# A change to a kernel

A Trainium2 kernel in raw Bass. Each change is traced through the code before it is run; then its result is given, and at the end why.

## The inputs

From the reference program:

~~~python
D_MODEL = 1024
BATCH = 1
SEQ = 256
DEPTH = 2
MEM_LEN = 256
N_EVEN = (DEPTH + 1) // 2
N_ODD = DEPTH // 2
EPS = 1e-6
NEG_BIG = -1e30
TINY = 1e-30
HGRN_HEADS = 4
HGRN_DK = 128
HGRN_DV = 128
HGRN_WIDTH = HGRN_HEADS * HGRN_DK
HGRN_CHUNK = 64
CONV_CH = D_MODEL - HGRN_WIDTH
CONV_WIDTH = 31
EVEN_IN = 4 * HGRN_WIDTH + 2 * CONV_CH
DA_HEADS = 8
DA_HEAD_DIM = 64
DA_VDIM = 2 * DA_HEAD_DIM
ODD_IN = 3 * DA_HEADS * 2 * DA_HEAD_DIM
Q_BLOCK = 128
REL_BUCKETS = 32
REL_MAX_DIST = 128
XA_HEADS = 4
XA_HEAD_DIM = D_MODEL // XA_HEADS
N_GROUPS = 4
EXPERTS_PER_GROUP = 4
N_EXPERTS = N_GROUPS * EXPERTS_PER_GROUP
TOP_K = 2
EXPERT_FF = 512
kernel_name = "hybrid_hgrn2_conv_diffattn_hmoe"
_drawn_inputs = setup_inputs
def setup_inputs(seed: int = 0) -> dict:
    key = jax.random.key(seed)
    ks = iter(jax.random.split(key, 40))
    nrm = lambda shape, scale: jax.random.normal(next(ks), shape, jnp.float32) * scale
    gain = lambda shape: 1.0 + nrm(shape, 0.05)
    D = D_MODEL
    return {
        "x": nrm((BATCH, SEQ, D), 1.0),
        "mem": nrm((BATCH, MEM_LEN, D), 1.0),
        "rel_bias": nrm((REL_BUCKETS, DA_HEADS), 0.5),
        "mem_norm_g": gain((D,)),
        "final_norm_g": gain((D,)),
        "hgrn_lb": nrm((N_EVEN, HGRN_WIDTH), 0.5),
        "norm_mix_g": gain((DEPTH, D)),
        "norm_xattn_g": gain((DEPTH, D)),
        "norm_ffn_g": gain((DEPTH, D)),
        "even_w_in": nrm((N_EVEN, D, EVEN_IN), D ** -0.5),
        "even_w_out": nrm((N_EVEN, HGRN_HEADS * HGRN_DV + CONV_CH, D), (HGRN_HEADS * HGRN_DV + CONV_CH) ** -0.5),
        "hgrn_norm_g": gain((N_EVEN, HGRN_DV)),
        "conv_dw": nrm((N_EVEN, CONV_WIDTH, CONV_CH), CONV_WIDTH ** -0.5),
        "conv_db": nrm((N_EVEN, CONV_CH), 0.02),
        "conv_ln_g": gain((N_EVEN, CONV_CH)),
        "conv_ln_b": nrm((N_EVEN, CONV_CH), 0.02),
        "odd_w_qkv": nrm((N_ODD, D, ODD_IN), D ** -0.5),
        "odd_w_out": nrm((N_ODD, DA_HEADS * DA_VDIM, D), (DA_HEADS * DA_VDIM) ** -0.5),
        "lam_q1": nrm((N_ODD, DA_HEAD_DIM), 0.1),
        "lam_k1": nrm((N_ODD, DA_HEAD_DIM), 0.1),
        "lam_q2": nrm((N_ODD, DA_HEAD_DIM), 0.1),
        "lam_k2": nrm((N_ODD, DA_HEAD_DIM), 0.1),
        "subln_g": gain((N_ODD, DA_VDIM)),
        "xa_wq": nrm((DEPTH, D, D), D ** -0.5),
        "xa_wkv": nrm((DEPTH, D, 2 * D), D ** -0.5),
        "xa_wo": nrm((DEPTH, D, D), D ** -0.5),
        "moe_w_grp": nrm((DEPTH, D, N_GROUPS), D ** -0.5),
        "moe_b_grp": nrm((DEPTH, N_GROUPS), 0.01),
        "moe_w_exp": nrm((DEPTH, D, N_EXPERTS), D ** -0.5),
        "moe_b_exp": nrm((DEPTH, N_EXPERTS), 0.01),
        "moe_w1": nrm((DEPTH, N_EXPERTS, D, EXPERT_FF), D ** -0.5),
        "moe_w3": nrm((DEPTH, N_EXPERTS, D, EXPERT_FF), D ** -0.5),
        "moe_w2": nrm((DEPTH, N_EXPERTS, EXPERT_FF, D), EXPERT_FF ** -0.5),
    }
def setup_inputs(seed=0):
    import zlib
    import numpy as np
    out = dict(_drawn_inputs(seed))
    spreads = {}
    factors = {'moe_b_grp': 3.312, 'moe_b_exp': 8.0}
    for name, (base, spread) in spreads.items():
        noise = np.random.default_rng([zlib.crc32(name.encode()), seed]).standard_normal(out[name].shape)
        drawn = base * np.exp(spread * noise) if base else spread * noise
        out[name] = __import__('jax').numpy.asarray(drawn.astype(out[name].dtype))
    for name, factor in factors.items():
        out[name] = (out[name] * factor).astype(out[name].dtype)
    return out
~~~

## The kernel

This version passes the check below. Parts that the changes do not touch are left out, as marked.

~~~python
import math
from contextlib import ExitStack
import numpy as np
import concourse.bass as bass
from concourse import mybir
F32 = mybir.dt.float32
I32 = mybir.dt.int32
R32 = mybir.dt.float32r
ALU = mybir.AluOpType
ACT = mybir.ActivationFunctionType
AX = mybir.AxisListType
P = 128
D, S, M = 1024, 256, 256
KD = D // P
# ... lines 15 to 33 left out
RELS = 32
LEVELS = 7
# ... lines 36 to 46 left out
MIXC = (LEVELS + 1) * P + HH * CONVW
EARLY = 256 + DH + BW
def t5_onehot():
    rel = 2 * P - 1 - np.arange(BW)
    n = np.maximum(rel, 0)
    half = RELS // 2
    nf = np.maximum(n, 1).astype(np.float32)
    large = half + (np.log(nf / half) / np.float32(math.log(128 / half)) * half).astype(np.int32)
    bucket = np.where(n < half, n, np.clip(large, 0, RELS - 1))
# ... lines 56 to 60 left out
def shape_constants():
# ... lines 62 to 68 left out
    for lev in range(1, LEVELS + 1):
        m = 2 ** (lev - 1)
# ... lines 71 to 74 left out
class Own:
# ... lines 76 to 79 left out
    def inc(self, ins, sem):
        self.n[sem.name] = self.n.get(sem.name, 0) + 1
        ins.then_inc(sem, 1)
        self.last = (sem, self.value(sem))
    def wait(self, back=0):
        self.eng.wait_ge(self.last[0], self.last[1] - back)
# ... lines 86 to 93 left out
def build(nc, a, out):
    ctx = ExitStack()
    with ctx:
# ... lines 97 to 100 left out
        def in_place_of(name, at, shape):
            return nc.alloc_sbuf_tensor_at(f"{name}_{at}_r", [P, *shape], R32, offset=offsets[name] + 4 * at)
# ... lines 103 to 108 left out
        memT = sb("memT", [P, KD, M])
        kmem = sb("kmem", [P, KD, M])
        vmem = sb("vmem", [P, TB, D])
        AR = 13432
        arena = sb("arena", [P, AR])
# ... lines 114 to 126 left out
        masks = mixc[:, 0:(LEVELS + 1) * P].rearrange("p (l t) -> p l t", t=P)
        dwT = mixc[:, (LEVELS + 1) * P:].rearrange("p (c j) -> p c j", j=CONVW)
# ... lines 129 to 149 left out
        pieces = {True: (in_place_of("kmem", 0, [PIECES, 512]), in_place_of("vmem", 0, [PIECES, 512])),
                  False: (in_place_of("arena", 1024, [PIECES, 512]), in_place_of("arena", 3072, [PIECES, 512]))}
        fgate = carve(0, [1024])
        logf = carve(1024, [1024])
        bcum = carve(2048, [1024])
        qh = carve(3072, [1024])
        kh = carve(4096, [1024])
# ... lines 157 to 160 left out
        Ebuf = [carve(1024, [1024]), carve(0, [1024])]
        Qt = [carve(9336, [1024]), carve(10360, [1024])]
        Kt = [carve(11384, [1024]), carve(12408, [1024])]
        scanmask = xs[:, 0, :]
# ... lines 165 to 206 left out
        r1 = [carve(7292 + 2 * i, [TB, 1]) for i in range(10)]
        gate = carve(7312, [TB, NE])
        rank = carve(7344, [TB, NE + 2])
        nx = carve(7382, [NE])
        cumx = carve(7414, [NE + 1])
        zeros = carve(7432, [512])
        fgain = carve(8192, [D])
        def bank(b):
            return ps[:, b, :]
        def pair(pj):
            b = 2 * (pj % 2)
# ... lines 218 to 224 stand in the diff
            lev_done lev_read cross_done cross_read o_done o_read o_sq oms_ready ort_ready on_ready
            ot_done ct_done cv_ready cr_ready cn_ready cb_done
            xsc_done xmax_ready xexp_ready xp_ready xpt_done xpt_read xo_done
            dsc_done dsc_read dmax_ready dexp_ready da_ready dat_done dat_read do_done do_read
            rl_done rexp_in rexp_ready member_ready rank_done table_ready
            psel_ready g_done hsel_used hsel_ready h_done sil_ready hid_ready t_done hturn_ready pturn_ready scatter_done y_done ysb_ready
            expert_done w13_free y_out
# ... lines 232 to 238 stand in the diff
         lev_done, lev_read, cross_done, cross_read, o_done, o_read, o_sq, oms_ready, ort_ready, on_ready,
         ot_done, ct_done, cv_ready, cr_ready, cn_ready, cb_done,
         xsc_done, xmax_ready, xexp_ready, xp_ready, xpt_done, xpt_read, xo_done,
         dsc_done, dsc_read, dmax_ready, dexp_ready, da_ready, dat_done, dat_read, do_done, do_read,
         rl_done, rexp_in, rexp_ready, member_ready, rank_done, table_ready,
         psel_ready, g_done, hsel_used, hsel_ready, h_done, sil_ready, hid_ready, t_done, hturn_ready, pturn_ready, scatter_done, y_done, ysb_ready,
         expert_done, w13_free, y_out,
         xp, xg, xh, xH, xsil, xhid, xT, xt, xY, xy, xdone, xstep) = (q[n] for n in names)
        XSTEPS = 4
        def col_unit(w, c, by_row):
# ... lines 249 to 269 left out
        def read_count(L, u):
            mine = [v for v in range(u + 1) if (v in DVE_UNITS) == (u in DVE_UNITS)]
            per = len(DVE_UNITS) if u in DVE_UNITS else PROJ - len(DVE_UNITS)
            return (proj_read_dve if u in DVE_UNITS else proj_read_act), L * per + len(mine)
# ... lines 274 to 276 left out
        def wait_source(eng, n, blk):
            if n == N_MIX0:
                eng.wait_ge(x_in, 16)
            elif n == N_MEM:
                eng.wait_ge(mem_in, 16)
            elif n in (N_XA0, N_FFN0, N_XA1, N_FFN1):
# ... lines 283 to 285 left out
        def norm_buffers(n):
            if n == N_MEM:
                return kmem[:, :, :].rearrange("p a b -> p (a b)").rearrange("p (b d) -> p b d", b=TB), vmem, memT
# ... lines 289 to 299 left out
        def wait_piece_used(eng, L, u, k):
# ... lines 301 to 303 left out
            if n < 0:
                return
            if k == KD - 1:
                L_, i_ = divmod(n, len(SPLIT))
                eng.wait_ge(proj_done, L_ * PROJ + SPLIT[i_] + 1)
            else:
                eng.wait_ge(piece_used, n * (KD - 1) + k + 1)
        def turn_lo(L, t_):
            return hTlo[L == 0 and t_ == T_MIX]
        def norm_turn(n):
# ... lines 314 to 320 stand in the diff
            sp.dma_start(x[:, :, :], a["x"][0].rearrange("(b p) d -> p b d", p=P)).then_inc(x_in, 16)
            sp.wait_ge(small_in, 16)
            for L in range(DEPTH):
                for u in range(PROJ):
                    if u >= SLOTS:
                        sp.wait_ge(proj_done, L * PROJ + u - SLOTS + 1)
                    elif L > 0:
                        e = NE - 2 + u // EU
                        if u % EU == EU - 1:
                            sp.wait_ge(expert_done, (L - 1) * EX_DONE + e + 2)
# ... lines 331 to 347 left out
                for j in range(2):
                    for r in range(EU):
                        sp.wait_ge(proj_done, L * PROJ + PROJ - SLOTS + EU * j + r + 1)
                        load_expert(j, j, r)
                with sp.Fori(1, NE // 2) as it:
                    for j in range(2):
                        for r in range(EU):
                            if r == 0:
                                sp.wait_ge(w13_free, it * 2 + (L * NE + j - 1))
                            elif r == 2:
                                sp.wait_ge(expert_done, it * 2 + (L * EX_DONE + j))
                            load_expert(it * 2 + j, j, r)
            for b in range(TB):
                sp.wait_ge(y_out, b + 1)
                sp.dma_start(out[0].rearrange("(b p) d -> p b d", p=P)[:, b, :], xs[:, b, :]).then_inc(out_done, 16)
            sp.wait_ge(out_done, 32)
        @block.gpsimd
# ... lines 365 to 370 stand in the diff
                        n, hi, lo = piece(L, u, k)
                        pool.wait_ge(piece_hi, n + 1)
# ... lines 373 to 382 stand in the diff
            own = Own(act)
            act.dma_start(small[:, :], a["small"]).then_inc(small_in, 16)
            act.dma_start(early, a["early"]).then_inc(early_in, 16)
            act.wait_ge(small_in, 16)
            act.dma_start(norm_buffers(N_MEM)[0], a["mem"][0].rearrange("(b p) d -> p b d", p=P)).then_inc(mem_in, 16)
            act.dma_start(mixc[:, :], a["mixc"]).then_inc(mixc_in, 16)
            act.wait_ge(t5_row, 1)
            own.inc(s.activation(t5stage, bank(4)[0:DH, 0:BW], ACT.Copy), t5_read)
            own.wait()
            act.dma_start(bias_dram.ap(), t5stage).then_inc(t5_stored, 16)
# ... lines 393 to 397 left out
            def norm(n):
                src, dst, _ = norm_buffers(n)
# ... lines 400 to 406 left out
            def split(L, u, half):
                for k in range(4 * half, 4 * half + 4):
                    n, hi, _ = piece(L, u, k)
# ... lines 410 to 412 left out
                    own.inc(s.activation(hi, ring[:, slot(L, u), k * 512:(k + 1) * 512], ACT.Copy), piece_hi)
            def turn_hi(src, b, scale=1.0):
                own.inc(s.activation(hThi[:, 2 * b:2 * b + 2, :], src, ACT.Copy, scale=scale), hi_ready)
            def norm_T(n):
                if norm_turn(n) is not None:
                    for k in range(KD):
                        if k % 2 == 0:
                            act.wait_ge(tr_done, 4 * n + k // 2 + 1)
                        own.inc(s.activation(hThi[:, k, :], bank(4 + k // 2)[:, (k % 2) * S:(k % 2 + 1) * S],
                                             ACT.Copy, scale=gains[:, n, k:k + 1]), hi_ready if k % 2 else act_step)
# ... lines 423 to 426 left out
                    own.inc(s.activation(norm_buffers(n)[2][:, k, :], bank(4 + k // 2)[:, (k % 2) * S:(k % 2 + 1) * S],
                                         ACT.Copy, scale=gains[:, n, k:k + 1]), hT_act)
            def read_unit(L, u, dst, func=ACT.Copy):
                act.wait_ge(proj_done, L * PROJ + u + 1)
                own.inc(s.activation(dst, pair(L * PROJ + u), func), proj_read_act)
            def read_unit_T(L, u, dst, func=ACT.Copy):
                act.wait_ge(proj_done, L * PROJ + u + 1)
                own.inc(s.activation(dst, pair(L * PROJ + u).rearrange("p a (f t) -> p (a f) t", f=2), func),
                        proj_read_act)
            def flat(v):
# ... lines 437 to 443 stand in the diff
                read_unit(0, 0, flat(cacc[:, :, :].rearrange("p a b -> p (a b)")), ACT.Sigmoid)
                norm_T(N_MEM)
                split(0, 1, 1)
                act.wait_ge(tr_done, 4 * (N_MEM + 1))
                split(0, 2, 0)
                read_unit_T(0, 1, upad[:, :, PAD:])
                constants()
                split(0, 2, 1)
                split(0, 3, 0)
                read_unit(0, 2, flat(fgate), ACT.Sigmoid)
                split(0, 3, 1)
                split(0, 4, 0)
                read_unit(0, 3, flat(qh), ACT.Silu)
                act.wait_ge(f_ready, 1)
                own.inc(s.activation(lntmp, lntmp, ACT.Ln), act_step)
                own.inc(s.activation(logf, logf, ACT.Ln), ln_ready)
                split(0, 4, 1)
                split(0, 5, 0)
                read_unit(0, 4, vh[:, :, :])
                split(0, 5, 1)
                level_exp(1)
# ... lines 465 to 484 stand in the diff
                for b in range(2):
                    turn_hi(bank(6 + b).rearrange("p (f t) -> p f t", f=2), b, vecs[:, R_HG:R_HG + 1])
                act.wait_ge(cv_ready, 1)
                own.inc(s.activation(crt, cve, ACT.Sqrt), cr_ready)
                for c in range(HH):
                    if c % 2 == 0:
                        act.wait_ge(cb_done, c // 2 + 1)
                    own.inc(s.activation(csilu[:, c, :], bank(4 + c // 2)[:, (c % 2) * S:(c % 2 + 1) * S], ACT.Silu,
                                         bias=vecs[:, R_LNB + c:R_LNB + c + 1],
                                         scale=vecs[:, R_LNG + c:R_LNG + c + 1]), cs_ready)
# ... lines 495 to 503 left out
            def read_memory(u):
                if u < 8:
                    read_unit_T(1, u, kmem[:, 4 * (u - 6):4 * (u - 5), :])
                else:
                    read_unit(1, u, vmem[:, :, 512 * (u - 8):512 * (u - 7)])
            def mixer1():
                act.wait_ge(t5_stored, 16)
                act.dma_start(biasrev, bass.AP(bias_dram, 0, [[1, P], [BW, DH], [1, 2 * P]])).then_inc(t5_in, 16)
                for u in range(4):
                    split(1, u, 1)
                    split(1, u + 1, 0)
                    act.wait_ge(proj_done, PROJ + u + 1)
                    dst = (qd if u < 2 else kd)[:, 4 * (u % 2):4 * (u % 2) + 4, :]
                    own.inc(s.activation(dst, pair(PROJ + u).rearrange("p a (f t) -> p (a f) t", f=2), ACT.Copy,
                                         scale=0.125 if u < 2 else 1.0), proj_read_act)
# ... lines 519 to 522 left out
                read_unit(1, 4, vd[:, :, 0:512])
                split(1, 5, 1)
                read_unit(1, 5, vd[:, :, 512:1024])
# ... lines 526 to 556 left out
            def cross_attention(L):
                split(L, 12, 1)
                split(L, 13, 0)
                read_unit_T(L, 12, qx[:, 0:4, :])
                split(L, 13, 1)
                read_unit_T(L, 13, qx[:, 4:8, :])
# ... lines 563 to 580 left out
            def moe(L):
                if L == DEPTH - 1:
                    act.dma_start(fgain, a["final_norm_g"].unsqueeze(0).broadcast_to([P, D])).then_inc(fgain_in, 16)
# ... lines 584 to 589 left out
                per = {sil_ready: 2, act_step: 2, ysb_ready: 2}
                with act.Fori(0, NE // 2) as it:
                    own.enter(it, per)
                    for j in range(2):
# ... lines 594 to 596 left out
                        own.inc(s.activation(ysb[j][0:64, :], bank(5)[0:64, :], ACT.Copy), act_step)
# ... lines 598 to 628 left out
        def _(dve):
            v = nc.vector
            own = Own(dve)
            def step(ins, sem_=None):
                own.inc(ins, dve_step if sem_ is None else sem_)
                own.wait()
            def constants():
                lbv = vecs[:, R_LB:R_LB + 4]
                dve.wait_ge(small_in, 16)
                step(v.tensor_tensor(lbz, lbv, lbv, ALU.subtract), lb_zero)
                dve.wait_ge(early_in, 16)
                for i in range(2):
                    own.inc(v.tensor_tensor_reduce(lamrow[:, 2 * i, :], lamrow[:, 2 * i, :], lamrow[:, 2 * i + 1, :],
                                                   1.0, 0.0, ALU.mult, ALU.add, lam2[:, i:i + 1]), lam_dot)
# ... lines 643 to 645 left out
                step(v.tensor_tensor(lb, lbp, lbp, ALU.subtract))
                step(v.tensor_scalar(oml, lb, -1.0, 1.0, ALU.mult, ALU.add))
                step(v.tensor_scalar(sub, vecs[:, R_SUB:R_SUB + 1], 1.0 - LAM_INIT, None, ALU.mult))
                dve.wait_ge(lam_exp, 1)
                step(v.tensor_tensor(lamd, lamexp[:, 1:2], lamexp[:, 0:1], ALU.subtract))
                step(v.memset(lamv[:, 0:2], 1.0))
                for i in range(2):
                    step(v.tensor_scalar(lamv[:, 2 + i:3 + i], lamd, LAM_INIT, None, ALU.subtract))
            def norm(n):
                src, dst, _ = norm_buffers(n)
                wait_source(dve, n, 1)
                step(v.tensor_tensor_reduce(dst[:, 1, :], src[:, 1, :], src[:, 1, :], 1.0, 0.0, ALU.mult, ALU.add,
                                            ss[:, 1:2]))
                dve.wait_ge(sq_act, n + 1)
                own.inc(v.tensor_scalar(ms, ss, 1.0 / D, EPS, ALU.mult, ALU.add), ms_ready)
# ... lines 661 to 663 left out
            def turn_lo_part(L, t_, b, src, gain=None, waits=True):
                if waits:
                    dve.wait_ge(hi_ready, 4 * (4 * L + t_) + b + 1)
                for k in range(2):
                    lo, hi = turn_lo(L, t_)[:, 2 * b + k, :], hThi[:, 2 * b + k, :].bitcast(F32)
                    done = lo_ready if k else dve_step
                    if gain is None:
                        own.inc(v.tensor_tensor(lo, src[:, k * S:(k + 1) * S], hi, ALU.subtract), done)
                    else:
                        own.inc(v.scalar_tensor_tensor(out=lo, in0=src[:, k * S:(k + 1) * S], scalar=gain(k), in1=hi,
                                                       op0=ALU.mult, op1=ALU.subtract), done)
            def norm_T(n):
# ... lines 676 to 685 left out
                own.wait()
            def add_unit(L, u):
                h = (u % 2) * 512
                dve.wait_ge(proj_done, L * PROJ + u + 1)
                step(v.tensor_tensor(x[:, :, h:h + 512], x[:, :, h:h + 512], pair(L * PROJ + u), ALU.add), proj_read_dve)
            def head_norm(o, osq, nh, blocks):
                n = nh * TB
                dve.wait_ge(o_sq, blocks)
                step(v.tensor_reduce(oss[:, 0:n], osq.rearrange("p b (h c) -> p (b h) c", c=P), AX.X, ALU.add))
                own.inc(v.tensor_scalar(oms[:, 0:n], oss[:, 0:n], 1.0 / P, EPS, ALU.mult, ALU.add), oms_ready)
                dve.wait_ge(ort_ready, blocks)
                step(v.reciprocal(ors[:, 0:n], ort[:, 0:n]))
            def forget():
                wait_read(dve, 0, 2)
                for h in range(HH):
                    own.inc(v.tensor_scalar(fgate[:, h * S:(h + 1) * S], fgate[:, h * S:(h + 1) * S],
                                            oml[:, h:h + 1], lb[:, h:h + 1], ALU.mult, ALU.add), dve_step)
                own.wait()
                step(v.tensor_scalar(lntmp, fgate, 1e-30, LN_SPLIT, ALU.max, ALU.mult))
                own.inc(v.tensor_scalar(logf, fgate, 1.0 / LN_SPLIT, None, ALU.max), dve_step)
                step(v.tensor_scalar(lntmp, lntmp, 1.0, None, ALU.min), f_ready)
                own.inc(v.tensor_scalar(kh, fgate, -1.0, 1.0, ALU.mult, ALU.add), k_ready)
                step(v.memset(scanmask, 1.0))
# ... lines 709 to 740 stand in the diff
                    mk = masks[:, lev:lev + 1, :].to_broadcast([P, 8, P])
                    dve.wait_ge(lev_done, lev + 1)
                    if lev == 0:
                        step(v.tensor_tensor(scoresT, src, mk, ALU.mult), lev_read)
                    else:
                        t_ = lntmp.rearrange("p (n t) -> p n t", t=P)
                        step(v.tensor_tensor(t_, src, mk, ALU.mult), lev_read)
                        step(v.tensor_tensor(scoresT, scoresT, t_, ALU.add))
                taps = iter(range(CONVW))
                def tap():
                    j = next(taps, None)
                    if j is None:
                        return
                    for c in range(HH):
                        w = dwT[:, c, j:j + 1]
                        if j == 0:
                            ins = v.tensor_scalar(cacc[:, c, :], upad[:, c, 0:S], w, vecs[:, R_DB + c:R_DB + c + 1],
                                                  ALU.mult, ALU.add)
                        else:
                            ins = v.scalar_tensor_tensor(out=cacc[:, c, :], in0=upad[:, c, j:j + S], scalar=w,
                                                         in1=cacc[:, c, :], op0=ALU.mult, op1=ALU.add)
# ... lines 762 to 767 stand in the diff
                dve.wait_ge(mixc_in, 16)
# ... lines 769 to 781 stand in the diff
                        tap()
                take(LEVELS - 1)
                mul(LEVELS + 1)
                take(LEVELS)
                dve.wait_ge(cross_done, 1)
                step(v.tensor_copy(crossT[:, :, :], bank(4).rearrange("p (n t) -> p n t", t=P)), cross_read)
                for _ in range(CONVW):
                    tap()
                head_norm(ohsq, ohsq, HH, 1)
                o_ = oh[:, :, :].rearrange("p b (h c) -> p (b h) c", c=P)
                step(v.tensor_tensor(o_, o_, ors[:, 0:8].unsqueeze(2).to_broadcast([P, 8, P]), ALU.mult))
                step(v.tensor_tensor(oh[:, :, :], oh[:, :, :], gh[:, :, :], ALU.mult), on_ready)
                dve.wait_ge(ct_done, 1)
                for b_ in range(TB):
                    own.inc(v.bn_stats(bn[:, 6 * b_:6 * b_ + 6], bank(4 + b_)), dve_step)
                own.wait()
                for b_ in range(TB):
                    own.inc(v.bn_aggr(mv[:, 2 * b_:2 * b_ + 2], bn[:, 6 * b_:6 * b_ + 6]), dve_step)
                own.wait()
                own.inc(v.tensor_scalar(cve, mv.rearrange("p (b t) -> p b t", t=2)[:, :, 1], EPS, None, ALU.add), cv_ready)
                dve.wait_ge(cr_ready, 1)
                step(v.reciprocal(crs, crt))
                for b_ in range(TB):
                    own.inc(v.tensor_scalar(cnorm[:, b_, :], bank(4 + b_), mv[:, 2 * b_:2 * b_ + 1], crs[:, b_:b_ + 1],
                                            ALU.subtract, ALU.mult), cn_ready)
# ... lines 807 to 812 left out
            def mixer1():
                def front(j):
# ... lines 815 to 818 left out
                    for m in range(2):
                        step(v.tensor_tensor(sD[i][:, m, :, 0:nk], sc[:, m, :, 0:nk],
                                             biasd[:, 2 * hp:2 * hp + 2, 2 * P - nk:2 * P], ALU.add), dsc_read)
                    own.inc(v.tensor_reduce(dmx[:, 4 * i:4 * i + 4].rearrange("p (m h) -> p m h", m=2),
                                            sD[i][:, :, :, 0:nk], AX.X, ALU.max, negate=True), dmax_ready)
                def back(j):
# ... lines 825 to 830 left out
                    own.inc(v.tensor_tensor(sD[i][:, 1, :, 0:nk], sD[i][:, 1, :, 0:nk],
                                            rc[:, 2:4].unsqueeze(2).to_broadcast([P, 2, nk]), ALU.mult), dve_step)
                    own.wait()
                    for h in range(2):
                        own.inc(v.scalar_tensor_tensor(out=sD[i][:, 0, h, 0:nk], in0=sD[i][:, 0, h, 0:nk],
                                                       scalar=rc[:, h:h + 1], in1=sD[i][:, 1, h, 0:nk],
                                                       op0=ALU.mult, op1=ALU.add), da_ready)
# ... lines 838 to 845 left out
                own.wait()
                head_norm(od, odsq, DH, 2)
                for b_ in range(TB):
                    o_ = od[:, b_, :].rearrange("p (h c) -> p h c", c=P)
                    own.inc(v.tensor_tensor(o_, o_, ors[:, 8 * b_:8 * b_ + 8].unsqueeze(2).to_broadcast([P, 8, P]),
# ... lines 851 to 856 left out
            def cross_attention(L):
# ... lines 858 to 863 left out
                for c in range(4):
                    dve.wait_ge(xexp_ready, 8 * L + 2 * c + 2)
                    step(v.reciprocal(xrc[:, 2 * c:2 * c + 2], xsum[:, 2 * c:2 * c + 2]))
                    own.inc(v.tensor_tensor(px[:, c, :, :], px[:, c, :, :],
                                            xrc[:, 2 * c:2 * c + 2].unsqueeze(2).to_broadcast([P, 2, M]), ALU.mult), xp_ready)
# ... lines 869 to 872 left out
            def moe(L):
                n = N_FFN0 if L == 0 else N_FFN1
                norm_T(n)
                own.inc(v.memset(zeros, 0.0), dve_step)
                for b_ in (*pturn, ysb[0]):
                    own.inc(v.memset(b_, 0.0), dve_step)
                own.inc(v.memset(ysb[1], 0.0), ysb_ready)
                own.inc(v.memset(rank[:, :, NE:], -1.0), dve_step)
# ... lines 881 to 884 left out
                def build_psel(e):
                    for b_ in range(TB):
                        for j in range(2):
                            last = b_ == TB - 1 and j == 1
                            own.inc(v.tensor_scalar(psel[:, b_, j * CAP:(j + 1) * CAP], iota[:, 0:CAP],
                                                    at(rank, b_, e + j), None, ALU.is_equal),
                                    psel_ready if last else dve_step)
                tie2 = ties.unsqueeze(1).to_broadcast([P, TB, NE])
                tie4 = ties[:, NE - NG:].unsqueeze(1).to_broadcast([P, TB, NG])
                g4, e16 = lg[:, :, 0:NG], lg[:, :, NG:]
                wide4 = lambda c: c.to_broadcast([P, TB, NG])
                wide = lambda c: c.to_broadcast([P, TB, NE])
                dve.wait_ge(rl_done, L + 1)
                step(v.tensor_tensor(lg, ps[:, 0:TB, 0:NG + NE],
                                     rbias[L].unsqueeze(1).to_broadcast([P, TB, NG + NE]), ALU.add))
                step(v.tensor_reduce(r1[0], g4, AX.X, ALU.max))
                step(v.tensor_tensor(r4[0], g4, wide4(r1[0]), ALU.subtract), rexp_in)
# ... lines 902 to 905 left out
                step(v.tensor_tensor(r16[0].rearrange("p b (g e) -> p b g e", g=NG), e16.rearrange("p b (g e) -> p b g e", g=NG),
                                     r4[2].unsqueeze(3).to_broadcast([P, TB, NG, EPG]), ALU.add))
# ... lines 908 to 912 left out
                step(v.scalar_tensor_tensor(out=r16[4], in0=r16[3], scalar=-2 * BIG, in1=r16[0], op0=ALU.mult, op1=ALU.add))
                step(v.tensor_reduce(r1[6], r16[4], AX.X, ALU.max))
                step(v.tensor_tensor(r1[7], r1[6], r1[4], ALU.subtract), rexp_in)
# ... lines 916 to 919 left out
                step(v.tensor_tensor(r16[1], r16[3], r16[5], ALU.add), member_ready)
                dve.wait_ge(rexp_ready, 2 * L + 2)
                step(v.tensor_reduce(r1[2], r4[1], AX.X, ALU.add))
                step(v.reciprocal(r1[3], r1[2]))
                step(v.tensor_scalar(r1[9], r1[8], 1.0, None, ALU.add))
# ... lines 925 to 929 left out
                step(v.tensor_tensor(gate, r16[6], r16[7], ALU.add))
                dve.wait_ge(rank_done, L + 1)
                rk = rank[:, :, 0:NE]
                step(v.tensor_scalar(rk, bank(5)[:, 0:TB * NE].rearrange("p (b e) -> p b e", b=TB), 1.0, None, ALU.add))
                step(v.tensor_tensor(rk, rk, r16[1], ALU.mult))
                step(v.tensor_scalar(rk, rk, 1.0, None, ALU.subtract))
# ... lines 936 to 938 left out
                step(v.tensor_tensor(cnt, r16[1][:, 0, :], r16[1][:, 1, :], ALU.add))
                step(v.tensor_scalar(nx, cnt, float(CAP), None, ALU.is_gt))
                for i in range(2, S // CAP):
                    step(v.tensor_scalar(cumx[:, 0:NE], cnt, float(CAP * i), None, ALU.is_gt))
                    step(v.tensor_tensor(nx, nx, cumx[:, 0:NE], ALU.add))
                step(v.tensor_copy(cumx[:, 0:1], xcarry))
                step(v.tensor_tensor_scan(cumx[:, 1:NE + 1], ones[:, 0:NE], nx, xcarry, ALU.mult, ALU.add))
                step(v.tensor_copy(xcarry, cumx[:, NE:NE + 1]))
                step(v.tensor_copy(xtab[:, :], cumx), table_ready)
                def build_pgate(e, o):
                    for b_ in range(TB):
                        for j in range(2):
                            at_ = (j ^ o) * CAP
                            own.inc(v.tensor_scalar(pgate[o][:, b_, at_:at_ + CAP], iota[:, 0:CAP], at(rank, b_, e + j),
                                                    at(gate, b_, e + j), ALU.is_equal, ALU.mult), dve_step)
                def take_gather(half, g, at_=6):
                    dve.wait_ge(g_done, g)
                    own.inc(v.tensor_tensor(hsel[:, 4 * half:4 * half + 4, :], bank(at_).rearrange("p (k t) -> p k t", t=P),
                                            gains[:, n, 4 * half:4 * half + 4].unsqueeze(2).to_broadcast([P, 4, P]),
# ... lines 958 to 961 left out
                own.wait()
                per = {dve_step: 3 + 8, psel_ready: 1, hid_ready: 2, hturn_ready: 2, pturn_ready: 2, hsel_ready: 2}
# ... lines 964 to 987 left out
                for b_ in range(TB):
                    own.inc(v.tensor_tensor(x[:, b_, :].rearrange("p (c n) -> p c n", c=2),
                                            x[:, b_, :].rearrange("p (c n) -> p c n", c=2),
                                            ps[:, 2 * b_:2 * b_ + 2, :], ALU.add), x_new)
                own.wait()
            def further(e, n):
                x0, x1 = rounds(v, e)
                with dve.If(x1 > x0):
                    with dve.Fori(x0, x1) as X:
                        own.wait()
# ... lines 998 to 1000 left out
                        v.tensor_scalar(r_, r_, float(CAP), None, ALU.subtract).then_inc(xstep, 1)
# ... lines 1002 to 1010 left out
                        v.tensor_tensor(hselx, bank(4).rearrange("p (k t) -> p k t", k=KD),
                                        gains[:, n, :].unsqueeze(2).to_broadcast([P, KD, CAP]), ALU.mult).then_inc(xh, 1)
# ... lines 1013 to 1035 left out
            dve.wait_ge(fgain_in, 16)
# ... lines 1037 to 1040 left out
        def _(pe):
# ... lines 1042 to 1045 left out
            def norm_T(n):
# ... lines 1047 to 1049 left out
                if n == N_MEM:
                    pe.wait_ge(lo_ready, 4)
# ... lines 1052 to 1063 left out
            def split_unit(L, u, t_, transposed, first=False):
# ... lines 1065 to 1069 left out
                for k in range(KD):
                    n, w_hi, w_lo = piece(L, u, k)
                    if first and k % 2 == 0:
                        pe.wait_ge(lo_ready, 4 * (4 * L + t_) + k // 2 + 1)
                    pe.wait_ge(piece_lo, n + 1)
# ... lines 1075 to 1082 left out
                    ins.then_inc(piece_used if k < KD - 1 else proj_done, 1)
            def unit(L, u, src, transposed, part=None):
                pj = L * PROJ + u
                if pj >= 2:
                    wait_read(pe, *divmod(pj - 2, PROJ))
                pe.wait_ge(landed[slot(L, u)], arrival(L, u))
                w = ring[:, slot(L, u), :].rearrange("p (k n) -> p k n", k=KD)
                dst = pair(pj)
                if transposed:
                    for f in range(4) if part is None else (2 * part, 2 * part + 1):
                        for k in range(KD):
                            ins = t.matmul(dst[:, f // 2, (f % 2) * S:(f % 2 + 1) * S], w[:, k, f * P:(f + 1) * P],
                                           src[:, k, :], start=(k == 0), stop=(k == KD - 1))
                else:
                    for b in range(TB) if part is None else (part,):
                        for k in range(KD):
                            ins = t.matmul(dst[:, b, :], src[:, k, b * P:(b + 1) * P], w[:, k, :],
                                           start=(k == 0), stop=(k == KD - 1))
                if part != 0:
                    ins.then_inc(proj_done, 1)
            def mixer0():
                def level(lev):
                    if lev == 0:
                        kk, qq = kh, qh
                        pe.wait_ge(k_ready, 1)
                        wait_read(pe, 0, 3)
# ... lines 1109 to 1114 stand in the diff
                            ins = t.matmul(bank(4)[:, h * P:(h + 1) * P], kk[:, h * S:h * S + P],
                                           qq[:, h * S + P:(h + 1) * S], start=True, stop=True)
                        ins.then_inc(cross_done, 1)
                        return
                    if lev >= 2:
                        pe.wait_ge(lev_read, lev - 1)
                    for i in range(8):
                        at = i * P
                        ins = t.matmul(bank(4 + 2 * (lev % 2) + i // 4)[:, (i % 4) * P:(i % 4 + 1) * P],
                                       kk[:, at:at + P], qq[:, at:at + P], start=True, stop=True)
                    ins.then_inc(lev_done, 1)
                split_unit(0, 0, T_MIX, True, True)
                norm_T(N_MEM)
                for u in range(1, 4):
                    split_unit(0, u, T_MIX, True)
                wait_hT(N_MEM)
# ... lines 1131 to 1147 stand in the diff
                pe.wait_ge(cross_read, 1)
                for h in range(HH):
                    hv = slice(h * P, (h + 1) * P)
                    t.matmul(bank(4)[:, hv], scoresT[:, 2 * h, :], vh[:, 0, hv], start=True, stop=True)
                for h in range(HH):
                    hv = slice(h * P, (h + 1) * P)
                    t.matmul(bank(5)[:, hv], scoresT[:, 2 * h + 1, :], vh[:, 1, hv], start=True, stop=False)
                    ins = t.matmul(bank(5)[:, hv], crossT[:, h, :], vh[:, 0, hv], start=False, stop=True)
                ins.then_inc(o_done, 1)
                pe.wait_ge(conv_done, HH)
                pe.wait_ge(o_read, 1)
                for b in range(TB):
# ... lines 1160 to 1165 stand in the diff
                        at = (h % 2) * S + b * P
                        ins = t.transpose(bank(6 + h // 2)[:, at:at + P], oh[:, b, h * P:(h + 1) * P], ident)
                ins.then_inc(ot_done, 1)
                pe.wait_ge(cn_ready, TB)
                for c in range(HH):
                    for b in range(TB):
                        at = (c % 2) * S + b * P
                        ins = t.transpose(bank(4 + c // 2)[:, at:at + P], cnorm[:, b, c * P:(c + 1) * P], ident)
                    if c % 2 == 1:
                        ins.then_inc(cb_done, 1)
                split_unit(0, 10, T_OUT, False, True)
                split_unit(0, 11, T_OUT, False)
            def mixer1():
# ... lines 1179 to 1201 left out
                for j in range(DH):
                    hp, i = j // 2, j % 2
                    if j + 1 < DH:
                        scores(j + 1)
                        unit(1, 6 + j // 2, memT, j < 4, part=i)
# ... lines 1207 to 1224 left out
                unit(1, 9, memT, False, part=1)
# ... lines 1226 to 1235 left out
            def cross_attention(L):
# ... lines 1237 to 1242 left out
                for c in range(4):
                    i, hp = c // 2, c % 2
                    for j in range(2):
                        for k in range(2):
                            f = 2 * (2 * hp + j) + k
                            ins = t.matmul(bank(4 + c)[:, j * M:(j + 1) * M], qx[:, f, i * P:(i + 1) * P],
                                           kmem[:, f, :], start=(k == 0), stop=(k == 1))
# ... lines 1250 to 1258 left out
                for f in range(KD):
                    for m in range(2):
                        ins = t.matmul(bank(4 + f // 2)[:, (f % 2) * S:(f % 2 + 1) * S], vmem[:, m, f * P:(f + 1) * P],
# ... lines 1262 to 1266 left out
            def moe(L):
# ... lines 1268 to 1284 left out
                def gather(half, ks=range(4), to=6):
                    for k in (4 * half + k_ for k_ in ks):
# ... lines 1287 to 1315 left out
                def second(j, hidden, dst, swap, done):
                    pe.wait_ge(landed[slot(L, PROJ + EU * j + 2)], where(j, 2))
                    w = ring[:, slot(L, PROJ + EU * j + 2), :].rearrange("p (c m n) -> p c m n", c=2, m=2)
                    for c in range(2):
                        for m in range(2):
                            at = m * P + c * CAP
                            for o in range(2):
                                half = slice(64 * (o ^ swap), 64 * (o ^ swap) + 64)
                                ins = t.matmul(dst[half, :], hidden[:, at:at + CAP],
# ... lines 1325 to 1346 left out
                with pe.Fori(0, NE // 2) as it:
                    for j in range(2):
# ... lines 1349 to 1374 left out
                        with pe.If(x1 > x0):
                            with pe.Fori(x0, x1) as X:
# ... lines 1377 to 1390 left out
                                for b in range(TB):
                                    for o in range(2):
                                        half = slice(64 * o, 64 * o + 64)
                                        ins = t.matmul(bank(2 * b + o), tsbx[half, b * P:(b + 1) * P], ysbx[half, :],
# ... lines 1395 to 1448 left out
~~~

## The check

Each version is built for the chip and then run in the instruction-level simulator with its race detector on. The run must end, and the outputs must be finite and agree with the reference within bounds. A version can fail by a data race, a semaphore race, a deadlock, NaN or inf, wrong values, a read of memory that it has not written, or a refusal by the build. The simulator fills memory that was never written with NaN and refuses most reads of bytes that still belong to an earlier tile.

## Change 1, to the kernel above

~~~diff
--- before.py
+++ after.py
@@ -218,7 +218,7 @@
             return ps[:, b:b + 2, :]
         landed = [sem(f"landed{i}") for i in range(SLOTS)]
         names = """x_in mem_in small_in mixc_in early_in t5_stored t5_in
-            fgain_in out_done piece_hi piece_lo piece_used hi_ready lo_ready qk_zero proj_done proj_read_act proj_read_dve act_step dve_step upad_zero
+            fgain_in out_done piece_hi piece_lo piece_used hi_ready lo_ready b_ready kt_zero kt_ready proj_done proj_read_act proj_read_dve act_step dve_step upad_zero
             t5_row t5_read t5_turned t5_ready lb_zero lb_exp lam_dot lam_exp
             sq_act ms_ready rt_ready rs_ready xs_act xs_dve tr_done cs_ready hT_act hT_dve x_new
             f_ready ln_ready k_ready conv_done arg_ready exp_ready lev_ready
@@ -232,7 +232,7 @@
             xp xg xh xH xsil xhid xT xt xY xy xdone xstep""".split()
         q = {n: sem(n) for n in names}
         (x_in, mem_in, small_in, mixc_in, early_in, t5_stored, t5_in,
-         fgain_in, out_done, piece_hi, piece_lo, piece_used, hi_ready, lo_ready, qk_zero, proj_done, proj_read_act, proj_read_dve, act_step, dve_step, upad_zero,
+         fgain_in, out_done, piece_hi, piece_lo, piece_used, hi_ready, lo_ready, b_ready, kt_zero, kt_ready, proj_done, proj_read_act, proj_read_dve, act_step, dve_step, upad_zero,
          t5_row, t5_read, t5_turned, t5_ready, lb_zero, lb_exp, lam_dot, lam_exp,
          sq_act, ms_ready, rt_ready, rs_ready, xs_act, xs_dve, tr_done, cs_ready, hT_act, hT_dve, x_new,
          f_ready, ln_ready, k_ready, conv_done, arg_ready, exp_ready, lev_ready,
@@ -314,7 +314,11 @@
             return {N_MIX0: (0, T_MIX), N_XA0: (0, T_XA), N_MIX1: (1, T_MIX), N_XA1: (1, T_XA)}.get(n)
         def plain_turns(n):
             return sum(norm_turn(m) is None for m in range(n + 1))
-        TAPS_BEFORE, TAPS_PER_LEVEL = 8, 3
+        def halves(b_, lev):
+            m = 2 ** (lev - 1)
+            w = b_.rearrange("p (n s m) -> p n s m", s=2, m=m)
+            return w[:, :, 0, :], w[:, :, 1, :], m
+        TAPS_BEFORE, TAPS_AFTER, TAPS_PER_LEVEL = 8, 9, 3
         block = ctx.enter_context(nc.Block())
         @block.sync
         def _(sp):
@@ -365,6 +369,30 @@
         def _(pool):
             g_ = nc.gpsimd
             g_.memset(upad[:, :, 0:PAD], 0.0).then_inc(upad_zero, 1)
+            def args(lev):
+                if lev == 1:
+                    pool.wait_ge(b_ready, 1)
+                elif lev > 2:
+                    pool.wait_ge(lev_ready, lev - 2)
+                    pool.wait_ge(kt_ready, lev - 2)
+                b0, b1, m = halves(bcum, lev)
+                e0, e1, _ = halves(Ebuf[lev % 2], lev)
+                ref = b0[:, :, m - 1:m].to_broadcast([P, 512 // m, m])
+                g_.tensor_tensor(e0, ref, b0, ALU.subtract).then_inc(arg_ready, 1)
+                if m < P:
+                    ins = g_.tensor_tensor(e1, b1, ref, ALU.subtract)
+                else:
+                    ins = g_.tensor_copy(e1, b1)
+                ins.then_inc(arg_ready, 1)
+            def weigh_k(lev):
+                pool.wait_ge(exp_ready, lev)
+                if lev == 1:
+                    pool.wait_ge(k_ready, 1)
+                    pool.wait_ge(kt_zero, 2)
+                else:
+                    pool.wait_ge(lev_done, lev - 1)
+                g_.tensor_tensor(halves(Kt[lev % 2], lev)[0], halves(kh, lev)[0], halves(Ebuf[lev % 2], lev)[0],
+                                 ALU.mult).then_inc(kt_ready, 1)
             for L in range(DEPTH):
                 for u in SPLIT:
                     for k in range(KD):
@@ -373,10 +401,11 @@
                         g_.tensor_tensor(lo, ring[:, slot(L, u), k * 512:(k + 1) * 512], hi.bitcast(F32),
                                          ALU.subtract).then_inc(piece_lo, 1)
                     if (L, u) == (0, 5):
-                        pool.wait_ge(t5_stored, 16)
-                        pool.wait_ge(proj_done, 6)
-                        for b_ in (*Qt, *Kt):
-                            g_.memset(b_, 0.0).then_inc(qk_zero, 1)
+                        for lev in range(1, LEVELS + 2):
+                            args(lev)
+                            if lev > 1:
+                                weigh_k(lev - 1)
+                        weigh_k(LEVELS + 1)
         @block.scalar
         def _(act):
             s = nc.scalar
@@ -437,7 +466,7 @@
                 return v.rearrange("p (a b) -> p a b", a=2)
             def mixer0():
                 def level_exp(lev):
-                    act.wait_ge(arg_ready, lev)
+                    act.wait_ge(arg_ready, 2 * lev)
                     own.inc(s.activation(Ebuf[lev % 2], Ebuf[lev % 2], ACT.Exp), exp_ready)
                 split(0, 0, 1)
                 split(0, 1, 0)
@@ -465,20 +494,20 @@
                 level_exp(2)
                 read_unit(0, 5, gh[:, :, :], ACT.Sigmoid)
                 level_exp(3)
+                read_unit_T(0, 6, kmem[:, 0:4, :])
                 level_exp(4)
-                read_unit_T(0, 6, kmem[:, 0:4, :])
                 level_exp(5)
                 read_unit_T(0, 7, kmem[:, 4:8, :])
                 level_exp(6)
+                level_exp(7)
                 read_unit(0, 8, vmem[:, :, 0:512])
-                level_exp(7)
-                read_unit(0, 9, vmem[:, :, 512:1024])
                 level_exp(8)
                 act.wait_ge(o_done, 1)
                 own.inc(s.activation(oh[:, :, :], ps[:, 4:6, :], ACT.Copy), o_read)
                 own.wait()
                 own.inc(s.activation(ohsq[:, :, :], oh[:, :, :], ACT.Square), o_sq)
                 split(0, 10, 0)
+                read_unit(0, 9, vmem[:, :, 512:1024])
                 act.wait_ge(oms_ready, 1)
                 own.inc(s.activation(ort[:, 0:8], oms[:, 0:8], ACT.Sqrt), ort_ready)
                 act.wait_ge(ot_done, 1)
@@ -709,32 +738,18 @@
                 step(v.memset(scanmask.rearrange("p (a b) -> p a b", b=P)[:, :, 0:1], 0.0))
                 dve.wait_ge(ln_ready, 1)
                 step(v.tensor_tensor(logf, logf, lntmp, ALU.add))
-                step(v.tensor_tensor_scan(bcum, scanmask, logf, 0.0, ALU.mult, ALU.add))
+                step(v.tensor_tensor_scan(bcum, scanmask, logf, 0.0, ALU.mult, ALU.add), b_ready)
             def mixer0():
-                def halves(b_, lev):
-                    m = 2 ** (lev - 1)
-                    w = b_.rearrange("p (n s m) -> p n s m", s=2, m=m)
-                    return w[:, :, 0, :], w[:, :, 1, :], m
-                def args(lev):
-                    b0, b1, m = halves(bcum, lev)
-                    e0, e1, _ = halves(Ebuf[lev % 2], lev)
-                    ref = b0[:, :, m - 1:m].to_broadcast([P, 512 // m, m])
-                    own.inc(v.tensor_tensor(e0, ref, b0, ALU.subtract), dve_step)
-                    if m < P:
-                        ins = v.tensor_tensor(e1, b1, ref, ALU.subtract)
-                    else:
-                        ins = v.tensor_copy(e1, b1)
-                    step(ins, arg_ready)
                 def mul(lev):
-                    q0_, q1_, _ = halves(Qt[lev % 2], lev)
-                    k0_, k1_, _ = halves(Kt[lev % 2], lev)
-                    e0, e1, _ = halves(Ebuf[lev % 2], lev)
                     dve.wait_ge(exp_ready, lev)
                     if lev == 1:
                         wait_read(dve, 0, 3)
-                        dve.wait_ge(qk_zero, 4)
-                    own.inc(v.tensor_tensor(q1_, halves(qh, lev)[1], e1, ALU.mult), dve_step)
-                    step(v.tensor_tensor(k0_, halves(kh, lev)[0], e0, ALU.mult), lev_ready)
+                        dve.wait_ge(proj_done, 6)
+                        for b_ in Qt:
+                            own.inc(v.memset(b_, 0.0), dve_step)
+                        own.wait()
+                    step(v.tensor_tensor(halves(Qt[lev % 2], lev)[1], halves(qh, lev)[1], halves(Ebuf[lev % 2], lev)[1],
+                                         ALU.mult), lev_ready)
                 def take(lev):
                     b_ = 4 + 2 * (lev % 2)
                     src = ps[:, b_:b_ + 2, :].rearrange("p a (n t) -> p (a n) t", t=P)
@@ -762,6 +777,9 @@
                         own.inc(ins, conv_done if j == CONVW - 1 else dve_step)
                     own.wait()
                 constants()
+                dve.wait_ge(t5_stored, 16)
+                for b_ in Kt:
+                    own.inc(v.memset(b_, 0.0), kt_zero)
                 wait_read(dve, 0, 1)
                 step(v.tensor_tensor(upad[:, :, PAD:], upad[:, :, PAD:], cacc[:, :, :], ALU.mult))
                 dve.wait_ge(upad_zero, 1)
@@ -769,13 +787,10 @@
                 for _ in range(TAPS_BEFORE):
                     tap()
                 forget()
-                args(1)
-                args(2)
-                for _ in range(TAPS_BEFORE):
+                for _ in range(TAPS_AFTER):
                     tap()
                 mul(1)
                 for lev in range(3, LEVELS + 2):
-                    args(lev)
                     take(lev - 3)
                     mul(lev - 1)
                     for _ in range(TAPS_PER_LEVEL):
@@ -1109,6 +1124,7 @@
                     else:
                         kk, qq = Kt[lev % 2], Qt[lev % 2]
                         pe.wait_ge(lev_ready, lev)
+                        pe.wait_ge(kt_ready, lev)
                     if lev == LEVELS + 1:
                         pe.wait_ge(lev_read, LEVELS)
                         for h in range(HH):
@@ -1131,17 +1147,9 @@
                 split_unit(0, 4, T_MIX, False)
                 level(0)
                 split_unit(0, 5, T_MIX, False)
-                level(1)
-                level(2)
-                unit(0, 6, memT, True)
-                level(3)
-                unit(0, 7, memT, True)
-                level(4)
-                unit(0, 8, memT, False)
-                level(5)
-                unit(0, 9, memT, False)
-                level(6)
-                level(7)
+                for half in range(7):
+                    unit(0, 6 + half // 2, memT, half < 4, part=half % 2)
+                    level(half + 1)
                 level(8)
                 wait_read(pe, 0, 4)
                 pe.wait_ge(lev_read, LEVELS + 1)
@@ -1160,6 +1168,7 @@
                     for c in range(HH):
                         ins = t.transpose(bank(4 + b)[:, c * P:(c + 1) * P], cacc[:, c, b * P:(b + 1) * P], ident)
                 ins.then_inc(ct_done, 1)
+                unit(0, 9, memT, False, part=1)
                 pe.wait_ge(on_ready, 1)
                 for h in range(HH):
                     for b in range(TB):
~~~

### Trace

1. Hunks in order.
- Semaphores: `qk_zero` goes; `b_ready`, `kt_zero`, `kt_ready` come.
- `halves` moves to shared scope; `TAPS_AFTER` = 9.
- Pool gains `args` (reads `bcum`, writes `Ebuf`) and `weigh_k` (reads `kh`, `Ebuf`, writes `Kt`).
- Pool at (0,5): the four memsets and their waits on `t5_stored` and `proj_done` 6 go; the args/weigh_k loop comes.
- ACT: `level_exp` waits 2·lev; the reads of units 6, 8 and 9 move.
- DVE: the scan increments `b_ready`; `mul` zeroes `Qt` and writes only the Q half.
- DVE: `Kt` memsets after `constants()`, behind `t5_stored` only.
- DVE: the `args` calls go.
- PE: `level` waits `kt_ready`; units 6 to 9 run in halves; unit 9 part 1 comes after `ct_done`.

2. Operands. The new Pool instructions touch only arena buffers, no PSUM. The shapes [P, 512//m, m] are those DVE used. All operands are `carve` views with no R32 view among them. Space does not grow.

3. Counts. Each `args` increments `arg_ready` twice, and ACT waits 2·lev. Can args(2) increments fill the wait for 2? Both increments of args(1) come from earlier instructions on the same queue. The Trainium skill, page "GPSIMD Engine Reference", states that a core starts the next instruction as soon as it finishes its share of the one before and that completion needs all eight cores, so args(1) completes first. `exp_ready`, `lev_ready`, `kt_ready` each reach 8. `kt_zero` reaches 2, matching `wait_ge(kt_zero, 2)`.

4. `Ebuf` reuse. args(3) overwrites Ebuf[1], read by mul(1) and weigh_k(1). It waits `lev_ready` 1 and `kt_ready` 1; both imply `exp_ready` 1. args(8) waits 6 and 6 in the same way.
Ebuf[1] is carve(0), which is `fgate`; Ebuf[0] is carve(1024), which is `logf`. args(1) waits `b_ready`, carried by the scan itself, the last reader of `logf`. The last reader of `fgate` is `own.inc(v.tensor_scalar(kh, fgate, ...), k_ready)`, with no wait on `k_ready`. Later `step` calls wait on `dve_step` before the scan issues; the DVE queue is strict FIFO, so the `kh` instruction precedes those. The same relation covered the old DVE `args(1)`, now extended by `b_ready`. A small doubt stays on how the detector treats queue order across different semaphores. args(2) has no wait but follows the `b_ready` wait on Pool.

5. `Kt` reuse. weigh_k(3) rewrites Kt[1], read by PE level(1). It waits `lev_done` 2, that is levels 0 and 1 done. weigh_k(8) waits 7: levels 0 to 6, and level 6 read Kt[0]. weigh_k(2) writes Kt[0] after the `kt_zero` 2 wait in weigh_k(1). Write after write against weigh_k(lev−2) is covered through `kt_ready`, level(lev−2), `lev_done`. For `Qt`: mul(lev−1) follows take(lev−3), which waits `lev_done` lev−2, covering level lev−3, the reader of that parity. Closed by `dve.wait_ge(lev_done, lev + 1)`.

6. Deadlock? PE order: unit 6 p0, L1, 6 p1, L2, 7 p0, L3, 7 p1, L4, 8 p0, L5, 8 p1, L6, 9 p0, L7, L8. `unit` waits for the read of pj−2.
- Unit 8 p0 needs read 6. ACT does it after exp 3; args(3) needs mul(1) and weigh_k(1); read 6 needs 6 p1, after L1. All available.
- Unit 9 p0 needs read 7, after exp 5; args(5) needs mul(3), which needs take(1) and exp 3, and weigh_k(3), which needs `lev_done` 2. Read 7 needs 7 p1, after L3. Available.
- L4 needs exp 4, which follows read 6. L6 needs exp 6 after read 7. L8 needs exp 8 after read 8, which needs 8 p1, after L5. No cycle.
- mul(1) waits `proj_done` 6, from split_unit(0,5), which needs `piece_lo` of unit 5; Pool issues those before `args`.
- ACT read 9 waits `proj_done` 10, from unit 9 p1 after `ct_done`, which needs `conv_done` and `o_read`. `o_read` precedes it on ACT; the taps finish before `head_norm`. ACT then does the Sqrt that `on_ready` needs, and PE issued 9 p1 before waiting `on_ready`. Open only at `split(0, 10, 0)`, whose waits are left out; it may wait on piece use from unit 5, already done.
- The DVE wait on `t5_stored` early: ACT waits `t5_row` near its start, then stores. It depends on PE lines left out; ACT blocks there before its `mixer0` already, so PE produces `t5_row` without DVE's `mixer0`.
- Taps: 8 + 9 + 18 exceeds 31; `next(taps, None)` returns quietly.

7. PSUM. Units 6 and 8 use banks 0–1, 7 and 9 banks 2–3, levels 4–7. Parts write separate banks, and only part 1 increments `proj_done`. Read 9 targets `vmem[:, :, 512:1024]` after `split(0, 10, 0)`. `pieces[True]` lies over `kmem` and `vmem`, `pieces[False]` over arena 1024 and 3072. Which set unit 10 takes is in lines left out; `kmem` and `vmem` must survive to cross-attention, and the old code read units 6 to 9 into them before that split, so unit 10's pieces cannot be there. The arena pieces overlap `logf`, `bcum`, `qh`, `kh`; their last Pool readers finish before `kt_ready` 8, hence before `o_done`, which ACT awaits before the split.

8. Removed waits. The old block zeroed both `Qt` and `Kt` behind `t5_stored` 16 and `proj_done` 6. The new code keeps `proj_done` 6 for `Qt` and `t5_stored` for `Kt`. Is that split right? Qt spans 9336 to 11384 and Kt 11384 to 13432 elements. `Qt` keeps both, since DVE passed the `t5_stored` wait earlier. `Kt` loses `proj_done` 6. That matters if a buffer live during units 0 to 5 lies over 11384 to 13432. One candidate is `hTlo[True]`, selected by `turn_lo` for `L == 0 and t_ == T_MIX`, read by PE in split units 0 to 5. At [KD, S] it holds 2048 elements, exactly the span of Qt and also of Kt. Its placement and that of `t5stage` are left out. The printed lines show two guards and two regions of equal size, one guard kept on each, and show no tenant of the Kt range that is read before `proj_done` 6.

9. `mul(1)`: memsets of Qt, `own.wait()` on the last `dve_step` count, then the write of Qt[1]; PE reads after `lev_ready`. `Kt` zeros reach PE through `kt_zero`, weigh_k(1), `kt_ready`. Stale halves from lev−2 remain in Qt and Kt as before, finite and masked in `take`. Values are unchanged.

10. Weighing. No printed line shows a fault: counts agree, reuse of `Ebuf`, `Kt`, `Qt` is guarded, and no wait cycle appears. The riskiest new access is the early `Kt` memset, closed on the printed lines by `dve.wait_ge(t5_stored, 16)`; second is Pool's args(1) overwriting `fgate`, closed by `pool.wait_ge(b_ready, 1)`. Should either fail, it would show as a data race. The forecast is a pass, with moderate confidence.

Verdict before the run: it passes the check (chance of passing: 62 in 100).

### Result

The version passed the check.

## Why change 1 passed

A near version read memory that it had not written, or went out of bounds:

~~~text
RuntimeError: Attempt to read data for sbuf tensor arena (id: 13) accessed memory that's potentially conflicting with
  - arena_9336_r_50 (line 102, 
~~~

From that version to this one:

~~~diff
--- before.py
+++ after.py
@@ -746,4 +746,7 @@
                         wait_read(dve, 0, 3)
                         dve.wait_ge(proj_done, 6)
+                        for b_ in Qt:
+                            own.inc(v.memset(b_, 0.0), dve_step)
+                        own.wait()
                     step(v.tensor_tensor(halves(Qt[lev % 2], lev)[1], halves(qh, lev)[1], halves(Ebuf[lev % 2], lev)[1],
                                          ALU.mult), lev_ready)
~~~

The weakest place is the zeroing of `Qt`, which the change moves from Pool to DVE. `mul` writes only `halves(Qt[lev % 2], lev)[1]`, 512 of 1024 elements, while PE's `level` reads `qq[:, at:at + P]` for 8 blocks of 128, the whole buffer. Before the first such read of each buffer, the other half is written under the arena name, in the printed lines, only by `own.inc(v.memset(b_, 0.0), dve_step)` in mul(1).

The near version lacks those three lines. Its message reports a read of `arena` conflicting with `arena_9336_r_50`. By the format in `in_place_of`, that name is an R32 tensor placed at arena offset 9336, where `Qt[0]` starts. It is likely `hTlo[True]`; its definition is left out. The reader is not named; the three lines write only `Qt`, and the only reader of `Qt` in the printed lines is `level`.

The rule is the check's, and the message shows a case of it: most reads of bytes still belonging to an earlier tile are refused. The memsets rewrite both `Qt` buffers (9336 to 11384) as arena. `dve.wait_ge(proj_done, 6)` holds them until units 0 to 5 are done. `own.wait()` orders them before the half write, and `lev_ready` orders both before PE.

`Kt` is covered likewise by its memsets, `kt_zero` 2 and `kt_ready`. On a chip the stale values would enter the matmul ahead of the mask in `take`; their effect there is not run.

The trace in hindsight. Steps 8 and 9 decided it: `Qt` keeps `proj_done` 6 and is zeroed before its half write. Step 9 did not state that PE, at levels 1 to 7, also reads the half that `mul` leaves unwritten at that level, which is why the memsets are needed. The message supports step 8's split of the guards: an R32 tenant starts at 9336, on the `Qt` side, though its extent is not printed. Step 10 ranked the `Kt` memset riskiest, whereas the near fault lay at `Qt`. The pass settles, for the simulator only, step 4's `fgate` doubt and the early `Kt` memset. Steps 6 (`split(0, 10, 0)`, `t5_row`), 7 (unit 10's pieces) and 8 (placement of `hTlo`, `t5stage`) rested on left-out lines.

To carry over. When the zeroing of a buffer moves between engines and later code writes only half of that buffer while a matmul reads all of it, check that a full write under the buffer's own name still precedes the first read. Check also that it waits for the last reader of any tensor aliased onto those bytes.
